# A change to a kernel

A Trainium2 kernel in Tile. Each change is traced through the code before it is run; then its result is given, and at the end why.

## The inputs

From the reference program:

~~~python
D_MODEL = 1024
BATCH = 1
SEQ = 1024
DEPTH = 1
DEC_BATCH = 8
DEC_SEQ = 8
PAST_LEN = 8192
PAGE_SIZE = 128
MIX_WIDTH = D_MODEL
W_A = MIX_WIDTH // 4
W_B = MIX_WIDTH // 4
W_C = MIX_WIDTH // 4
W_D = MIX_WIDTH - W_A - W_B - W_C
CONV_W = 4
RG_HEADS = 4
RG_HD = W_A // RG_HEADS
RG_C = 8.0
SSD_HEAD_DIM = 64
SSD_HEADS = W_B // SSD_HEAD_DIM
SSD_GROUPS = 2
SSD_STATE = 64
SSD_CHUNK = 64
SSD_BC = SSD_GROUPS * SSD_STATE
SSD_CONV_CH = W_B + 2 * SSD_BC
GDN_HEAD_DIM = 64
GDN_HEADS = W_C // GDN_HEAD_DIM
GDN_CHUNK = 64
GDN_CONV_CH = 3 * W_C
S5_GROUP = 16
S5_GROUPS = W_D // S5_GROUP
S5_STATE = 64
ALPHA = (2.0 * DEPTH) ** 0.25
BETA_OUT = (8.0 * DEPTH) ** -0.25
IN_SPLITS = (W_A, W_A,
             SSD_CONV_CH, SSD_HEADS, W_B,
             GDN_CONV_CH, GDN_HEADS, GDN_HEADS, W_C,
             W_D, W_D)
IN_COLS = sum(IN_SPLITS)
kernel_name = "hybrid_rglru_ssd_gdn_s5_step"
F32 = jnp.float32
_first_inputs = setup_inputs
_narrow_inputs = setup_inputs
~~~

The reference program's inputs, by name, type and shape:

~~~text
x_prompt: float32 [1, 1024, 1024]
x_sample: float32 [8, 8, 1024]
cache_rglru_conv: float32 [1, 8, 3, 256]
state_rglru: float32 [1, 8, 256]
cache_ssd_conv: float32 [1, 8, 3, 512]
state_ssd: float32 [1, 8, 4, 64, 64]
cache_gdn_conv: float32 [1, 8, 3, 768]
state_gdn: float32 [1, 8, 4, 64, 64]
state_s5_re: float32 [1, 8, 16, 64]
state_s5_im: float32 [1, 8, 16, 64]
w_in: float32 [1, 1024, 2828]
w_out: float32 [1, 1024, 1024]
ln_g: float32 [1, 1024]
ln_b: float32 [1, 1024]
rg_conv_w: float32 [1, 4, 256]
rg_conv_b: float32 [1, 256]
rg_gate_a_w: float32 [1, 4, 64, 64]
rg_gate_a_b: float32 [1, 256]
rg_gate_x_w: float32 [1, 4, 64, 64]
rg_gate_x_b: float32 [1, 256]
rg_lambda: float32 [1, 256]
ssd_conv_w: float32 [1, 4, 512]
ssd_conv_b: float32 [1, 512]
ssd_dt_bias: float32 [1, 4]
ssd_a_log: float32 [1, 4]
ssd_d: float32 [1, 4]
ssd_norm_w: float32 [1, 256]
gdn_conv_w: float32 [1, 4, 768]
gdn_conv_b: float32 [1, 768]
gdn_dt_bias: float32 [1, 4]
gdn_a_log: float32 [1, 4]
gdn_norm_w: float32 [1, 64]
s5_lambda_re: float32 [1, 16, 64]
s5_lambda_im: float32 [1, 16, 64]
s5_log_dt: float32 [1, 16]
s5_b_re: float32 [1, 16, 64, 16]
s5_b_im: float32 [1, 16, 64, 16]
s5_c_re: float32 [1, 16, 16, 64]
s5_c_im: float32 [1, 16, 16, 64]
s5_d: float32 [1, 256]
s5_glu_w: float32 [1, 256, 256]
s5_glu_b: float32 [1, 256]
~~~

## The kernel

This version passes the check below. Parts that the changes do not touch are left out, as marked.

~~~python
import math
from contextlib import ExitStack
import concourse.bass as bass
import concourse.tile as tile
from concourse import mybir
from concourse._compat import with_exitstack
F32 = mybir.dt.float32
F32R = mybir.dt.float32r
F16 = mybir.dt.float16
BF = mybir.dt.bfloat16
I32 = mybir.dt.int32
AF = mybir.ActivationFunctionType
OP = mybir.AluOpType
AX = mybir.AxisListType.X
PS = bass.MemoryType.PSUM
DR = bass.MemoryType.DRAM
P = 128
NP = 1024
NS = 64
T = NP + NS
CL = NP + 88
SW = CL + 3
NB = 8
ALPHA = 2.0 ** 0.25
BLOCKS = ((0, 320), (320, 704), (704, 1088))
C_AX, C_AG, C_XBC, C_DT, C_BG, C_QKV, C_BD, C_CG, C_DU, C_DG = (
    0, 256, 512, 1024, 1028, 1284, 2052, 2060, 2316, 2572)
def seqs(ap):
    return ap.rearrange("p (b e) -> p b e", e=11)
def toks(ap):
    return ap.rearrange("p (b e) -> p b e", e=8)
@with_exitstack
def hybrid_step(ctx, tc, I, O, dbg=None):
# ... lines 34 to 37 left out
    V = nc.vector
    G = nc.gpsimd
    tt, ts, stt = V.tensor_tensor, V.tensor_scalar, V.scalar_tensor_tensor
    I = {k: v[0] if k not in ("x_prompt", "x_sample") else v for k, v in I.items()}
    con = ctx.enter_context(tc.tile_pool(name="con", bufs=1))
    xp = ctx.enter_context(tc.tile_pool(name="xp", bufs=1))
    wp = ctx.enter_context(tc.tile_pool(name="wp", bufs=4))
    sm = ctx.enter_context(tc.tile_pool(name="sm", bufs=8))
    bp = ctx.enter_context(tc.tile_pool(name="bp", bufs=2))
    cs = ctx.enter_context(tc.tile_pool(name="cs", bufs=6))
    cc = ctx.enter_context(tc.tile_pool(name="cc", bufs=2))
    dp_ = tc.tile_pool(name="dp", bufs=11, reuse_waits="tile")
    dp = dp_.__enter__()
    pg = ctx.enter_context(tc.tile_pool(name="pg", bufs=2, space=PS))
    pm = ctx.enter_context(tc.tile_pool(name="pm", bufs=3, space=PS))
    dr = ctx.enter_context(tc.tile_pool(name="dr", bufs=1, space=DR))
    uid = [0]
    def nm(s):
        uid[0] += 1
        return f"{s}_{uid[0]}"
    def const(shape, dt=F32, name="c"):
        n = nm(name)
        return con.tile(shape, dt, name=n, tag=n)
    def early(shape, dt=F32, name="c"):
        n = nm(name)
        return dp.tile(shape, dt, name=n, tag=n, bufs=1)
    def strip(pool, dt=F32, name="s"):
        return pool.tile([P, SW], dt, name=nm(name), tag="s")
    def tmp(name="t", dt=F32):
        return bp.tile([P, 256], dt, name=nm(name), tag="t")
    def small(shape, dt=F32, name="m"):
        n = 4 * math.prod(shape[1:])
        return sm.tile(shape, dt, name=nm(name), tag="m%d" % n, bufs={144: 5, 72: 1, 64: 4, 48: 2}.get(n, 8))
    banks = {"b": 2, "i": 3, "s": 1}
    turn = [0]
    def bank(name="p", tag="b"):
        if tag == "e":
            tag = "bisibi"[turn[0] % 6]
            turn[0] += 1
        return pm.tile([P, 512], F32, name=nm(name), tag=tag, bufs=banks[tag])
    def run(g):
        for _ in g:
            pass
    def merge(*streams):
        live = [[g, 0.0, w] for g, w in streams]
        while live:
            e = min(live, key=lambda e: e[1] / e[2])
            try:
                c = next(e[0])
                e[1] += c
                yield c
            except StopIteration:
                live.remove(e)
    def dump(name, ap):
        if dbg is not None and name in dbg:
            nc.sync.dma_start(dbg[name], ap)
    def bc(ap, n):
        return ap.unsqueeze(2).to_broadcast([ap.shape[0], ap.shape[1], n])
    def row(a):
        return a.rearrange("(o d) -> o d", o=1)
    xs2 = I["x_sample"].rearrange("b j d -> (b j) d")
    xp2 = I["x_prompt"][0]
    def load_x(i, x):
        n = NS if i == 0 else P
        nc.sync.dma_start(x[:n, :1024], xs2 if i == 0 else xp2[P * (i - 1):P * i])
        return x, n
    w_in = I["w_in"].rearrange("(k p) e -> p k e", p=P)
    lo_eng = [V]
    def load_w(parts, kn=4, pool=None):
        n = sum(b - a for a, b in parts)
        his, los = [], []
        if pool is not None:
            kp = 8 if 8 * n <= SW else 4
            big = [[strip(pool, F32R, name=nm_)[:, :kp * n].rearrange("p (k n) -> p k n", k=kp) for _ in range(8 // kp)] for nm_ in ("wh", "wl")]
        for k0 in range(0, 8, kn):
            wr = wp.tile([P, 536], F32, name=nm("wr"), tag="wr", bufs=2)
# ... lines 114 to 118 left out
            if pool is None:
                hv_, lv = (wp.tile([P, 536], F32R, name=nm(t), tag=t)[:, :kn * n].rearrange("p (k n) -> p k n", k=kn) for t in ("wh", "wl"))
# ... lines 121 to 139 left out
    def add_rows(key, src, n, w):
        rows[key] = at[0]
        G.dma_start(prm[at[0]:at[0] + n, :w], src)
        at[0] += n
# ... lines 144 to 162 left out
    xh = xp.tile([P, 8, T], F32R, name="xh", tag="xh")
    xl = xp.tile([P, 8, T], F32R, name="xl", tag="xl")
    def x_tile(i):
        x, n = load_x(i, strip(cs, name="x"))
        c0 = 0 if i == 0 else NS + P * (i - 1)
        for q in range(2):
            px = bank("px", "e")
            pv = px.rearrange("p (k t) -> p k t", k=4)
            for k in range(4):
                kk = 4 * q + k
                tr(pv[:, k, :n], x[:n, kk * P:(kk + 1) * P], idf[:n, :n])
            act(xh[:, 4 * q:4 * q + 4, c0:c0 + n], pv[:, :, :n], AF.Copy)
            tt(xl[:, 4 * q:4 * q + 4, c0:c0 + n], pv[:, :, :n], xh[:, 4 * q:4 * q + 4, c0:c0 + n].bitcast(F32), OP.subtract)
    pcol = const([P, off[6]], F32, "pcol")
    def columns():
        pps = bank("pps", "e")
        for t in range(6):
            tr(pps[:, off[t]:off[t + 1]], prm[:nrow[t], t * P:(t + 1) * P], idf[:nrow[t], :nrow[t]])
        V.tensor_copy(pcol, pps[:, :off[6]])
        for t0, r0, r1_ in ((0, 0, 5), (2, 0, 5), (4, 0, 5), (0, n768, n768 + 5), (2, n768, n768 + 5), (0, n512, nhalf)):
            z = pcol[:, off[t0]:off[t0 + 2]].rearrange("p (t r) -> p t r", t=2)[:, :, r0:r1_]
            ts(z, z, 0.5, None, op0=OP.mult)
        act(nega, hv[:, 8:16], AF.Exp)
        ts(nega, nega, -1.0, None, op0=OP.mult)
    nega = const([P, 8], F32, "nega")
    tiles_of = {"gdn_conv_w": 6, "ssd_conv_w": 4, "rg_conv_w": 2}
    def col(key, i):
        j, t = divmod(i, tiles_of.get(key, 6))
        c = off[t] + rows[key] + j
        return pcol[:, c:c + 1]
    def cached(key, i):
        c = off[i] + rows[key]
        return pcol[:, c:c + 24].rearrange("p (b e) -> p b e", e=3)
    def gemm_block(w, a, b, evac):
        whi, wlo = w
        ps = pg.tile([P, 512], F32, name=nm("pg"), tag="g")
        o = ps[:, :b - a]
        for k in range(8):
            mm(o, whi[k], xh[:, k, a:b], start=(k == 0), stop=False)
            mm(o, whi[k], xl[:, k, a:b], start=False, stop=False)
            mm(o, wlo[k], xh[:, k, a:b], start=False, stop=(k == 7))
        evac(a, b, o)
    def gemm_ch(c0, evac):
        w = load_w([(c0, c0 + P)])
        for a, b in BLOCKS:
            gemm_block(w, a, b, evac)
            yield 3.7
    flip = [0]
    def copy_out(dst, src):
        flip[0] += 1
        if flip[0] % 4:
            act(dst, src, AF.Copy)
        else:
            V.tensor_copy(dst, src)
    def gemm_strip(c0, key, i, pool):
        s = strip(pool, name="z")
        G.memset(s[:, 0:3], 0.0)
        G.tensor_copy(seqs(s[:, 1027:SW])[:, :, 0:3], cached(key, i))
        def evac(a, b, o):
            if a == 0:
                copy_out(seqs(s[:, 1027:SW])[:, :, 3:11], toks(o[:, :NS]))
                copy_out(s[:, 3:3 + b - NS], o[:, NS:])
            else:
                copy_out(s[:, 3 + a - NS:3 + b - NS], o)
        yield from gemm_ch(c0 + P * i, evac)
        return s
    def conv(s, wkey, bkey, i, nt):
        acc = strip(cc, name="acc")
        act(acc[:, :CL], s[:, :CL], AF.Identity, bias=col(bkey, i), scale=col(wkey, i))
        for j in range(1, 4):
            stt(acc[:, :CL], s[:, j:j + CL], col(wkey, j * nt + i), acc[:, :CL], OP.mult, OP.add)
        return acc
    def keep_tail(s, dst):
        G.tensor_copy(dst[:, 0:3], s[:, 1024:1027])
        G.tensor_copy(dst[:, 3:27].rearrange("p (b e) -> p b e", e=3), seqs(s[:, 1027:SW])[:, :, 8:11])
    def silu_compact(s, acc):
        a0, s0 = seqs(acc[:, NP:CL])[:, :, 3:11], toks(s[:, 0:NS])
        act(s0, a0, AF.Tanh)
        act(s[:, NS:T], acc[:, :NP], AF.Tanh)
        stt(s0, s0, 1.0, a0, OP.add, OP.mult)
        stt(s[:, NS:T], s[:, NS:T], 1.0, acc[:, :NP], OP.add, OP.mult)
    def new_tails():
        return tmp("tails")[:, :162].rearrange("p (t e) -> p t e", e=27)
    def store_tails(gt, nt, oi):
        t = 0
        while t < nt:
            n = min(2, nt - t)
            pt = bank("pt")
            for j in range(n):
                tr(pt[:27, j * P:(j + 1) * P], gt[:, t + j], idf)
            o = tmp("tl")
            copy_out(o[:27, :n * P], pt[:27, :n * P])
            nc.sync.dma_start(O[oi][0, 0, :, t * P:(t + n) * P], o[0:3, :n * P])
            nc.sync.dma_start(O[oi + 8][0].rearrange("b r c -> (b r) c")[:, t * P:(t + n) * P], o[3:27, :n * P])
            t += n
# ... lines 258 to 295 left out
    def rsqrt_fine(o, x, n):
        b = small([P, n], name="b")
        V.tensor_copy(b, x.bitcast(I32))
        ts(b, b, -0.5, 1597463007.0, op0=OP.mult, op1=OP.add)
        y = small([P, n], I32, name="y")
        V.tensor_copy(y, b)
        y = y.bitcast(F32)
        for i in range(4):
            tt(b, y, y, OP.mult)
            tt(b, b, x, OP.mult)
            ts(b, b, -0.5, 1.5, op0=OP.mult, op1=OP.add)
            tt(o if i == 3 else y, y, b, OP.mult)
    ud_d = [dr.tile([P, 8, 136], F32, name=f"dud{i}", tag=f"dud{i}") for i in range(2)]
    def load_s5():
        for i, key in enumerate(("ssd_dt_bias", "gdn_dt_bias", "ssd_a_log", "gdn_a_log", "ssd_d")):
            nc.sync.dma_start(hv[:, 4 * i:4 * i + 4], row(I[key]).to_broadcast([P, 4]))
        for j, key in enumerate(("s5_lambda_re", "s5_lambda_im")):
            nc.sync.dma_start(s5in[:8, j * P:(j + 1) * P], I[key].rearrange("(q g) n -> q (g n)", g=2))
        nc.sync.dma_start(s5in[:8, 256:258], I["s5_log_dt"].rearrange("(q g) -> q g", g=2))
        for j, key in enumerate(("s5_c_re", "s5_c_im")):
            for g in range(2):
                nc.sync.dma_start(s5in[:, 258 + j * P + g * 64:258 + j * P + g * 64 + 64], I[key].rearrange("(q g) i n -> g q i n", g=2)[g])
        nc.sync.dma_start(s5in[:, 514:770], row(I["s5_d"]).to_broadcast([P, 256]))
        for j, key in enumerate(("state_s5_re", "state_s5_im")):
            nc.sync.dma_start(s5in[:64, 770 + j * P:770 + (j + 1) * P], I[key].rearrange("b (q g) n -> (b q) (g n)", g=2))
    def u_tiles():
# ... lines 322 to 334 left out
        for i in range(2):
            nc.sync.dma_start(ud_d[i], us[i])
            U = strip(dp, name="U")[:, :T].rearrange("p (g c) -> p g c", g=8)
# ... lines 338 to 341 left out
    bg_d = dr.tile([9, P, 256], F32, name="bgd", tag="bgd")
    def gemm_tok():
        whi, wlo = load_w([(C_DT, C_DT + 260), (C_BD, C_BD + 8)], 2, cs)
        for i in range(9):
            c0 = 0 if i == 0 else NS + P * (i - 1)
            ps = pg.tile([P, 512], F32, name=nm("pg"), tag="g")
            o = ps[:, :268]
            for k in range(8):
                mm(o, xh[:, k, c0:c0 + P], whi[k], start=(k == 0), stop=False)
                mm(o, xl[:, k, c0:c0 + P], whi[k], start=False, stop=False)
                mm(o, xh[:, k, c0:c0 + P], wlo[k], start=False, stop=(k == 7))
            z = strip(cs, name="bg")
            t, g = z[:, :268], z[:, 268:524]
            act(t, o, AF.Copy)
# ... lines 356 to 360 left out
    def decays(x, bias, na):
        xb = small([P, 9, 4], name="xb")
        tt(xb, x, bias.rearrange("p (o h) -> p o h", o=1).to_broadcast([P, 9, 4]), OP.add)
        d = softplus(xb.rearrange("p a b -> p (a b)"), 36)
        dt = const([P, 9, 4], F32, "dt")
        V.tensor_copy(dt.rearrange("p a b -> p (a b)"), d)
        da = small([P, 9, 4], name="da")
        tt(da, dt, na.rearrange("p (o h) -> p o h", o=1).to_broadcast([P, 9, 4]), OP.mult)
        daf = da.rearrange("p a b -> p (a b)")
        ps = bank("ac")
        mm(ps[:, 4:36], tri, daf[:, 4:36], start=True, stop=True)
        mm(ps[:, 0:4], tris, daf[:, 0:4], start=True, stop=True)
        mm(ps[:, 44:76], ones, daf[:, 4:36], start=True, stop=True)
        mm(ps[:, 40:44], seqm, daf[:, 0:4], start=True, stop=True)
        ac = const([P, 9, 4], F32, "ac")
        acf = ac.rearrange("p a b -> p (a b)")
        V.tensor_copy(acf, ps[:, 0:36])
        nac = const([P, 9, 4], F32, "nac")
        nacf = nac.rearrange("p a b -> p (a b)")
        ts(nacf, acf, -1.0, None, op0=OP.mult)
        ea = const([P, 9, 4], F32, "ea")
        act(ea, ac, AF.Exp)
        el = const([P, 9, 4], F32, "el")
        act(el.rearrange("p a b -> p (a b)"), ps[:, 40:76], AF.Exp)
        ed = const([P, 9, 4], F32, "ed")
        tt(ed.rearrange("p a b -> p (a b)"), ps[:, 40:76], nacf, OP.add)
        act(ed, ed, AF.Exp)
        return dt, ac, nac, ea, el, ed
    def chunk_cols(ti):
        return (0, NS) if ti == 0 else (NS + P * (ti - 1), P)
    magic = 1.5 * 2.0 ** 23
    yd_d = [dr.tile([P, 8, 136], F32, name=f"ydd{i}", tag=f"ydd{i}") for i in range(2)]
    zd_d = [dr.tile([P, T], F32, name=f"zdd{i}", tag=f"zdd{i}") for i in range(2)]
    def s5(dp):
        def dk(name):
            return dp.tile([P, 512], F32, name=nm(name), tag="k", bufs=4)
        def dt_(name):
            return dp.tile([P, 512], F32, name=nm(name), tag="w", bufs=4)
        def cmul(o, a, b, sh, e0=V, e1=V, conj=False):
            n = math.prod(sh)
            d = {1: "p (a) -> p a", 2: "p (a b) -> p a b", 3: "p (a b c) -> p a b c"}[len(sh)]
            kw = dict(zip("abc", sh))
            for j, (u, v, op) in enumerate((((a[0], b[0]), (a[1], b[1]), OP.add if conj else OP.subtract),
                                            ((a[0], b[1]), (a[1], b[0]), OP.subtract if conj else OP.add))):
                x, y = (dt_("cm")[:, :n].rearrange(d, **kw) for _ in range(2))
                e0.tensor_tensor(x, *u, OP.mult)
                e1.tensor_tensor(y, *v, OP.mult)
                e0.tensor_tensor(o[j], x, y, op)
# ... lines 409 to 462 left out
        def pr2(t, a, b):
            return t[:, 0, a:b], t[:, 1, a:b]
# ... lines 465 to 492 left out
        u4 = small([P, 2, 8], name="u4")
        cmul((u4[:, 0], u4[:, 1]), (u2[:, 0], u2[:, 1]), (u2[:, 0], u2[:, 1]), [8])
        u8 = early([P, 2, 8], F32, "u8")
        cmul((u8[:, 0], u8[:, 1]), (u4[:, 0], u4[:, 1]), (u4[:, 0], u4[:, 1]), [8])
        sq = small([P, 2, 8], name="sq")
        tt(sq, u8, u8, OP.mult)
        nr = small([P, 8], name="nr")
        tt(nr, sq[:, 0], sq[:, 1], OP.add)
        ts(nr, nr, -0.5, 1.5, op0=OP.mult, op1=OP.add)
        for j in range(2):
            tt(u8[:, j], u8[:, j], nr, OP.mult)
        ck = dk("ck")
        ctr = ck[:, 0:384].rearrange("p (r m) -> p r m", r=3)
        pc = bank("s5c", "e")
        for j in range(2):
            tr(pc[:, j * P:(j + 1) * P], s5in[:, 258 + j * P:258 + (j + 1) * P], idf)
        V.tensor_copy(ctr[:, 0:2], pc[:, :256].rearrange("p (a b) -> p a b", a=2))
        ts(ctr[:, 2], pc[:, P:256], -1.0, None, op0=OP.mult)
        drow = s5in[:, 514:770]
        kk = dk("kk")
        kst, dm = kk[:, :256], kk[:, 256:]
        G.affine_select(dm.rearrange("p (g i) -> p g i", i=16), drow.rearrange("p (g i) -> p g i", i=16), pattern=[[0, 16], [1, 16]],
                        compare_op=OP.is_equal, fill=0.0, base=112, channel_multiplier=-1)
        kv = kst.rearrange("p (q g i) -> p q g i", q=8, g=2)
        dv = dm.rearrange("p (q g i) -> p q g i", q=8, g=2)
        hin = early([P, 2, 64], F32, "hin")
        ph = bank("hin", "e")
        for j, key in enumerate(("state_s5_re", "state_s5_im")):
            tr(ph[:, j * 64:(j + 1) * 64], s5in[:64, 770 + j * P:770 + (j + 1) * P], idf[:64, :64])
        V.tensor_copy(hin, ph[:, :P].rearrange("p (a b) -> p a b", a=2))
        sf = early([P, 2, 72], F32, "sf")
        cd = dk("cd").rearrange("p (r q g i) -> p r q g i", r=2, q=8, g=2)
        G.memset(cd, 0.0)
        for r_ in range(2):
            for g in range(2):
                sl = slice(g * 64, (g + 1) * 64)
                G.tensor_copy(cd[sl, r_, :, g], ctr[sl, 2 * r_].rearrange("p (q i) -> p q i", i=16))
        def sums(hf):
            q0 = 4 * hf
            ab = strip(dp, name="ab")[:, :1024].rearrange("p (r q s j) -> p r q s j", r=2, q=4, s=8)
            pe = [pwr[:, r_, q0:q0 + 4].unsqueeze(3).to_broadcast([P, 4, 8, 16]) for r_ in range(2)]
            be = [bb[:, r_, q0:q0 + 4].unsqueeze(2).to_broadcast([P, 4, 8, 16]) for r_ in range(2)]
            cmul((ab[:, 0], ab[:, 1]), pe, be, [4, 8, 16])
            abf = ab.rearrange("p r q s j -> p r q (s j)")
            lg = strip(dp, name="lg")[:, :1024].rearrange("p (r q m) -> p r q m", r=2, q=4)
            for r_ in range(2):
                pl = bank("lg", "e")
                for q in range(4):
                    tr(pl[:, q * P:(q + 1) * P], abf[:, r_, q], idf)
                act(lg[:, r_].rearrange("p q m -> p (q m)"), pl, AF.Copy)
            pkk = bank("kst", "e")[:, :P].rearrange("p (q m) -> p q m", q=4)
            for q in range(4):
                for r_ in range(2):
                    mm(pkk[:, q], abf[:, r_, q], cd[:, r_, q0 + q].rearrange("p g i -> p (g i)"), start=(r_ == 0), stop=(r_ == 1))
            tt(kv[:, q0:q0 + 4].rearrange("p q g i -> p q (g i)"), pkk, dv[:, q0:q0 + 4].rearrange("p q g i -> p q (g i)"), OP.add)
            return lg
        def lags(hf):
            tz = strip(dp, name="tz")[:, :1024].rearrange("p (g t i) -> p g t i", g=8, t=8)
            for tp in range(2):
                pt = bank("tz", "e")
                for j in range(4):
                    t = 4 * tp + j
                    mm(pt[:, j * P:(j + 1) * P], wid[:, 16 * (7 - t):16 * (7 - t) + P], kst[:, hf * P:(hf + 1) * P], start=True, stop=True)
                act(tz[:, :, 4 * tp:4 * tp + 4], pt.rearrange("p (t g i) -> p g t i", t=4, g=8), AF.Copy)
            return tz
        def outs(hf):
            q0 = 4 * hf
            lo = strip(dp, name="lo")[:, :1024].rearrange("p (r q t i) -> p r q t i", r=2, q=4, t=8)
            pa = [pwa[:, r_, q0:q0 + 4].unsqueeze(3).to_broadcast([P, 4, 8, 16]) for r_ in range(2)]
            ce = [ctr[:, r_].rearrange("p (q i) -> p q i", i=16)[:, q0:q0 + 4].unsqueeze(2).to_broadcast([P, 4, 8, 16]) for r_ in range(3)]
            n = [4, 8, 16]
            for j, (u, v) in enumerate((((pa[0], ce[0]), (pa[1], ce[1])), ((pa[0], ce[2]), (pa[1], ce[0])))):
                x, y = (dt_("cm").rearrange("p (a b c) -> p a b c", a=4, b=8) for _ in range(2))
                G.tensor_tensor(x, *u, OP.mult)
                G.tensor_tensor(y, *v, OP.mult)
                G.tensor_tensor(lo[:, j], x, y, OP.subtract)
            return lo.rearrange("p r q t i -> p r q (t i)")
        def table(hf):
            q0 = 4 * hf
            tab = strip(dp, name="tab")[:, :1024].rearrange("p (r q c) -> p r q c", r=2, q=4)
            for j in range(2):
                (V if hf == 0 else G).tensor_copy(tab[:, j, :, 0], u8[:, j, q0:q0 + 4])
            s = 1
            while s < P:
                cmul(tuple(tab[:, j, :, s:2 * s] for j in range(2)), tuple(tab[:, j, :, 0:s] for j in range(2)),
                     tuple(tab[:, j, :, s - 1:s].to_broadcast([P, 4, s]) for j in range(2)), [4, s], *((V, V) if hf == 0 else (G, G)))
                s *= 2
            return tab[:, 0], tab[:, 1]
        def half_run(hf, U, lg, lo, tz, tab):
            q0 = 4 * hf
            g_ = strip(dp, name="G")[:, :T].rearrange("p (r q c) -> p r q c", r=2, q=4)
            for q in range(4):
                pv = bank("G", "e")[:, :272].rearrange("p (r c) -> p r c", r=2)
                for r_ in range(2):
                    for g in range(2):
                        mm(pv[g * 64:(g + 1) * 64, r_], lg[:, r_, q, g * 64:(g + 1) * 64], U[:, 2 * q + g], start=True, stop=True)
                act(g_[:, :, q], pv, AF.Copy)
            gp = g_[:, :, :, 8:]
            gd = strip(dp, name="gd")[:, :1024].rearrange("p (r q c) -> p r q c", r=2, q=4)
            cmul((gd[:, 0], gd[:, 1]), tab, (gp[:, 0], gp[:, 1]), [4, P], V, V, conj=True)
            for q in range(4):
                for r_ in range(2):
                    V.tensor_tensor_scan(gd[:, r_, q], mag8[:, q0 + q:q0 + q + 1].to_broadcast([P, P]), gd[:, r_, q], 0.0, OP.mult, OP.add)
            H = strip(dp, name="H")[:, :1096].rearrange("p (r q c) -> p r q c", r=2, q=4)
            V.memset(H[:, :, :, 8:9], 0.0)
            for r_ in range(2):
                V.tensor_copy(H[:, r_, :, 0:8], hin[:, r_].rearrange("p (b q) -> p q b", q=8)[:, q0:q0 + 4])
            cmul((H[:, 0, :, 9:], H[:, 1, :, 9:]), tab, (gd[:, 0], gd[:, 1]), [4, P], V, V)
            for r_ in range(2):
                V.tensor_copy(sf[:, r_, 64 + q0:64 + q0 + 4], H[:, r_, :, 136])
            a8 = tuple(bc(pw[:, r_, 8, q0:q0 + 4], 8) for r_ in range(2))
            hs = dt_("hs")[:, :64].rearrange("p (r q b) -> p r q b", r=2, q=4)
            cmul((hs[:, 0], hs[:, 1]), a8, (H[:, 0, :, 0:8], H[:, 1, :, 0:8]), [4, 8])
            for r_ in range(2):
                tt(sf[:, r_, 0:64].rearrange("p (b q) -> p q b", q=8)[:, q0:q0 + 4], hs[:, r_], g_[:, r_, :, 0:8], OP.add)
            ys = strip(dp, name="ys")[:, :T].rearrange("p (g c) -> p g c", g=8)
            tzf = tz.rearrange("p g t i -> p g (t i)")
            ysv = ys.rearrange("p (q g) c -> p g q c", g=2)
            for q in range(0, 4, 2):
                pv = [bank("y", "e")[:, :272].rearrange("p (q c) -> p q c", q=2) for _ in range(2)]
                for j in range(2):
                    for g2 in range(2):
                        mm(pv[g2][:, j], tzf[:, 2 * (q + j) + g2], U[:, 2 * (q + j) + g2], start=True, stop=False)
                    for r_ in range(2):
                        for g2 in range(2):
                            sl = slice(g2 * 64, (g2 + 1) * 64)
                            mm(pv[g2][:, j], lo[sl, r_, q + j], H[sl, r_, q + j, 0:136], start=False, stop=(r_ == 1))
                for g2 in range(2):
                    act(ysv[:, g2, q:q + 2], pv[g2], AF.Gelu)
            nc.sync.dma_start(yd_d[hf], ys)
            yt = strip(dp, name="yt")[:, :T].rearrange("p (t c) -> p t c", t=8)
            for g in range(8):
                nc.sync.dma_start(yt[g * 16:(g + 1) * 16], yd_d[hf][:, g].rearrange("(t i) c -> i t c", i=16))
            return yt.rearrange("p t c -> p (t c)")
        yield
        U0, U1 = U_
        lg0 = sums(0)
        lg1 = sums(1)
        tab0 = table(0)
        tz0 = lags(0)
        lo0 = outs(0)
        y0 = half_run(0, U0, lg0, lo0, tz0, tab0)
        tab1 = table(1)
        tz1 = lags(1)
        lo1 = outs(1)
        y1 = half_run(1, U1, lg1, lo1, tz1, tab1)
        pt = bank("sf", "e")
        for r_ in range(2):
            tr(pt[:72, r_ * P:(r_ + 1) * P], sf[:, r_], idf)
        o = tmp("sfo")
        V.tensor_copy(o[:72], pt[:72, :256])
        for r_ in range(2):
            nc.sync.dma_start(O[16 + r_][0].rearrange("b (q g) n -> (b q) (g n)", g=2), o[:64, r_ * P:(r_ + 1) * P])
            nc.sync.dma_start(O[8 + r_][0, 0].rearrange("(q g) n -> q (g n)", g=2), o[64:72, r_ * P:(r_ + 1) * P])
        yield
        glu = strip(dp, name="glu")[:, :512].rearrange("p (k f) -> p k f", k=2)
        nc.sync.dma_start(glu, I["s5_glu_w"].rearrange("(k p) f -> p k f", p=P))
        yts = (y0, y1)
        for f in range(2):
            s = strip(dp, name="sg")
            for a, b in BLOCKS:
                pb = bank("glu", "e")
                for k in range(2):
                    mm(pb[:, :b - a], glu[:, k, f * P:(f + 1) * P], yts[k][:, a:b], start=(k == 0), stop=(k == 1))
                act(s[:, a:b], pb[:, :b - a], AF.Tanh, bias=col("s5_glu_b", f), scale=0.5)
            stt(s[:, :T], s[:, :T], 1.0, yts[f], OP.add, OP.mult)
            nc.sync.dma_start(zd_d[f], s[:, :T])
    def gammas(wk, ti, ac, nac, heads, ptag, stag, bufs):
        n = NS if ti == 0 else P
        pr_ = bank("gam", ptag)
        pv = pr_[:n, :4 * n].rearrange("p (h t) -> p h t", h=4)
        neg = negs if ti == 0 else negp
        mm(pv, idb[:n, :n], neg.unsqueeze(1).to_broadcast([n, 4, n]), start=True, stop=False)
        for j, h in enumerate(heads):
            mm(pv[:, j], ac[:n, ti, h:h + 1].to_broadcast([n, n]), idf[:n, :n], start=False, stop=(j == 3), is_transpose=True)
        g = wk.tile([P, 4, P], F32, name=nm("gam"), tag=stag, bufs=bufs)
        for j, h in enumerate(heads):
            act(g[:n, j, :n], pv[:, j], AF.Exp, bias=nac[:n, ti, h:h + 1])
        return g
    def h4(z):
        return z.rearrange("p (h d) -> p h d", h=4)
    HO = (0, 2, 1, 3)
    def norms(tiles):
        ps = bank("ssq")
        pv = ps[:, :36].rearrange("p (c h) -> p c h", h=4)
        for hp, s in enumerate(tiles):
            z = strip(cc, name="sq")
            act(z[:, :T], s[:, :T], AF.Square)
            for ti in range(9):
                c0, n = chunk_cols(ti)
                mm(pv[:, ti, 2 * hp:2 * hp + 2], z[:, c0:c0 + P], half, start=True, stop=True)
        w = small([P, 36], name="ssq")
        ts(w, ps[:, :36], eps6, None, op0=OP.add)
        r = const([P, 9, 4], F32, "rn")
        rsqrt_fine(r.rearrange("p a b -> p (a b)"), w, 36)
        return r
    def gdn(wk, up, q, k, v, rk, rq):
        def r1(name, tag="r", bufs=3):
            return wk.tile([P, 256], F32, name=nm(name), tag=tag, bufs=bufs)
        def f16(name, tag, n, bufs):
            return wk.tile([P, n], F16, name=nm(name), tag=tag, bufs=bufs)
        dt, ac, nac, ea, el, ed = dec_c
        beta = const([P, 9, 4], F32, "beta")
        act(beta, raw[:, :, 4:8], AF.Tanh, scale=0.5)
        ts(beta, beta, 0.5, 0.5, op0=OP.mult, op1=OP.add)
        nea = const([P, 9, 4], F32, "nea")
        ts(nea, ea, -1.0, None, op0=OP.mult)
        rq2 = const([P, 9, 4], F32, "rq2")
        tt(rq2, rq, rq, OP.mult)
        ts(rq2, rq2, 1.0 / 4096, None, op0=OP.mult)
        rq8 = const([P, 9, 4], F32, "rq8")
        ts(rq8, rq, 0.125, None, op0=OP.mult)
        ah, al, tb, yb = (wk.tile([P, 4, P], F16, name=t, tag=t) for t in ("ah", "al", "tb", "yb"))
        for t in (ah, al, tb, yb):
            G.memset(t, 0.0)
        S = const([P, 2, P], F32, "S")
        V.memset(S, 0.0)
        def prep(ti):
            c0, n = chunk_cols(ti)
            c = slice(c0, c0 + n)
            pk = bank("kt", "i")
            for hp in range(2):
                tr(pk[:n, hp * P:(hp + 1) * P], k[hp][:, c], idf)
            for hp in range(2):
                tr(pk[:n, (2 + hp) * P:(3 + hp) * P], v[hp][:, c], idf)
            kh = r1("kh", "kh", 1)
            vt = r1("vt", "vk", 3)
            act(vt[:n], pk[:n, 256:], AF.Copy)
            tt(h4(kh[:n]), h4(pk[:n, :256]), bc(rk[:n, ti], 64), OP.mult)
            yield 0.4
            kd = r1("kd", "vk", 3)
            G.tensor_tensor(h4(kd[:n]), h4(kh[:n]), bc(ed[:n, ti], 64), OP.mult)
            gam = gammas(wk, ti, ac, nac, HO, "i", "g", 2)
            yield 0.6
            pT = bank("khT", "i")
            for hp in range(2):
                tr(pT[:, hp * n:(hp + 1) * n], kh[:n, hp * P:(hp + 1) * P], idf[:n, :n])
            for hp in range(2):
                copy_out(k[hp][:, c], pT[:, hp * n:(hp + 1) * n])
            yield 0.2
            A = wk.tile([P, 4, P], F32, name=nm("A"), tag="g", bufs=2)
            Pm = wk.tile([P, 4, P], F32, name=nm("Pm"), tag="py", bufs=3)
            pb = [bank("kq", "i")[:n, :4 * n].rearrange("p (y z t) -> p y z t", y=2, z=2) for _ in range(2)]
            for y, rhs in enumerate((k, q)):
                for hp in range(2):
                    for hh in range(2):
                        sl = slice(hh * 64, hh * 64 + 64)
                        mm(pb[hh][:, y, hp], k[hp][sl, c], rhs[hp][sl, c], start=True, stop=True)
            yield 1.7
            for hh in range(2):
                for hp in range(2):
                    h = 2 * hp + hh
                    stt(A[:n, 2 * hh + hp, :n], pb[hh][:, 0, hp], beta[:n, ti, h:h + 1], gam[:n, 2 * hh + hp, :n], OP.mult, OP.mult)
                tt(Pm[:n, 2 * hh:2 * hh + 2, :n], pb[hh][:, 1], gam[:n, 2 * hh:2 * hh + 2, :n], OP.mult)
            G.affine_select(A[:n, :, :n], A[:n, :, :n], pattern=[[0, 4], [1, n]], compare_op=OP.not_equal, fill=1.0, base=0, channel_multiplier=-1)
            yield 0.1
            return dict(ti=ti, n=n, c=c, vt=vt, kd=kd, A=A, P=Pm)
        def invert(d):
            n, A = d["n"], d["A"]
            nb = n // 64
            lo, hi = slice(0, 64), slice(64, P)
# ... lines 754 to 759 left out
            def pk(z):
                return z.rearrange("p (h t) -> p h t", h=4)
            def spread(dst, src):
                for s in blocks:
                    V.tensor_copy(dst[s, :, s], src[s])
# ... lines 765 to 767 left out
            X = Y = None
            for l in range(3 if n == NS else 6):
# ... lines 770 to 779 left out
                XY = f16("XY", "XY", 512, 2)
# ... lines 781 to 785 left out
                X, Y = pk(XY[:, :256]), pk(XY[:, 256:])
# ... lines 787 to 799 left out
            Yf = wk.tile([P, 4, P], F32, name=nm("Yf"), tag="py", bufs=3)
# ... lines 801 to 820 left out
        def state(d):
# ... lines 822 to 824 left out
            R = vt
            if not first:
                if ti == 0:
                    KS = [h4(bank("ks", t)[:n, :256]) for t in "sb"]
# ... lines 829 to 834 left out
                    sqm = wk.tile([P, 4, P], F32, name=nm("sqm"), tag="g", bufs=2).rearrange("p h t -> p (h t)").rearrange("p (b e j) -> p b e j", b=8, e=8)
# ... lines 836 to 838 left out
                    for hp in range(2):
                        for y, src in enumerate((k, q)):
                            msk = wk.tile([P, 4, P], F32, name=nm("mk"), tag="g", bufs=2).rearrange("p h t -> p (h t)").rearrange("p (b t) -> p b t", b=8)
# ... lines 842 to 854 left out
                R = r1("R")
# ... lines 856 to 864 left out
            W = r1("W")
            tt(h4(W)[:n], h4(pw_[:n, :256]), bc(beta[:n, ti], 64), OP.mult)
            yield 0.8
            if ti == 0:
                for hp in range(2):
# ... lines 870 to 876 left out
                    for hh in range(2):
                        h = 2 * hp + hh
                        wm = wk.tile([P, 4, P], F32, name=nm("wm"), tag="g", bufs=2).rearrange("p h t -> p (h t)").rearrange("p (b v) -> p b v", b=8)
# ... lines 880 to 927 left out
        def make(ti):
            ds[ti] = yield from prep(ti)
            yield from invert(ds[ti])
        def tail(ti):
            st = state(ds[ti])
            yield next(st)
            if ti:
                yield from finish(ds[ti - 1])
            yield from st
        seq = tuple(range(9))
        yield from make(0)
        for ti, nx in zip(seq, seq[1:] + (None,)):
            if nx is None:
                yield from tail(ti)
                yield from finish(ds[ti])
            else:
                yield from merge((tail(ti), 3.5), (make(nx), 9.0))
        po = tmp("Sout")[:, :P].rearrange("p (z v) -> p z v", z=2)
        for hh in range(2):
# ... lines 947 to 949 left out
    def ssd(wk, up, x, BT, CT):
        def r1(name):
            return wk.tile([P, 256], F32, name=nm(name), tag="b1", bufs=5)
        def g2(name):
            return wk.tile([P, 4, P], F32, name=nm(name), tag="b2", bufs=2)
# ... lines 955 to 963 left out
        def chunk(ti):
# ... lines 965 to 981 left out
            if last:
                yield from finish(*last.pop())
            pcb = [bank("cb0"), bank("cb1")]
            for g in range(2):
                sl = slice(g * 64, g * 64 + 64)
                mm(pcb[g][:n, :n], BT[sl, c], CT[sl, c], start=True, stop=True)
            M = g2("M")
# ... lines 989 to 1074 left out
                pe = bank("els")
                mm(pe[:, 0:8], e, sel0, start=True, stop=True)
                els = small([P, 8], name="els")
                V.tensor_copy(els, pe[:, 0:8])
                bm = g2("bm").rearrange("p h t -> p (h t)").rearrange("p (b n) -> p b n", b=8)
                tt(bm[:NS], bt[:NS, g * 64:g * 64 + 64].unsqueeze(1).to_broadcast([NS, 8, 64]), bc(selq, 64), OP.mult)
                ps = bank("hs")
                mm(ps, xw[:NS, g * P:(g + 1) * P], bm[:NS].rearrange("p b n -> p (b n)"), start=True, stop=True)
                G.tensor_tensor(st[:, g], st[:, g], bc(els, 64), OP.mult)
                tt(st[:, g], st[:, g], ps.rearrange("p (b n) -> p b n", b=8), OP.add)
                nc.sync.dma_start(O[13][0].rearrange("b (g hh) p n -> g (hh p) b n", hh=2)[g], st[:, g])
        for ti in range(9):
            yield from chunk(ti)
        yield from finish(*last.pop())
        pt = bank("hT")
        tr(pt[:, :P], Hs.rearrange("p h d -> p (h d)"), idf)
        o = tmp("ho")
        V.tensor_copy(o[:, :P], pt[:, :P])
        for g in range(2):
            nc.sync.dma_start(O[5][0, 0].rearrange("(g hh) p n -> g (hh p) n", hh=2)[g], o[:, g * 64:(g + 1) * 64])
    def rglru(wk, up, xc, out):
        gw = wk.tile([P, 4, P], F32, name=nm("gw"), tag="b2", bufs=2).rearrange("p (j i) m -> p j i m", j=2)
        G.memset(gw, 0.0)
        for j, key in enumerate(("rg_gate_a_w", "rg_gate_x_w")):
            for i in range(2):
                for hh in range(2):
                    sl = slice(hh * 64, hh * 64 + 64)
                    nc.sync.dma_start(gw[sl, j, i, sl], I[key][2 * i + hh])
        nl = small([P, 2], name="nl")
        ts(nl, pcol[:, rows["rg_lambda"]:rows["rg_lambda"] + off[1] + 1:off[1]], -1.0, None, op0=OP.mult)
        spl = softplus(nl, 2)
        c4 = const([P, 2, 2], F32, "c4")
        ts(c4[:, 0], spl, -4.0, None, op0=OP.mult)
        ts(c4[:, 1], spl, 4.0, None, op0=OP.mult)
        hf = small([P, 2, 9], name="hfin")
        for i in range(2):
            r, g = strip(up, name="r"), strip(up, name="gi")
            for j, dst in enumerate((r, g)):
                for a in range(0, CL, 384):
                    b = min(CL, a + 384)
                    pb = bank("rg")
                    mm(pb[:, :b - a], gw[:, j, i], xc[i][:, a:b], start=True, stop=True)
                    act(dst[:, a:b], pb[:, :b - a], AF.Tanh, bias=col(("rg_gate_a_b", "rg_gate_x_b")[j], i), scale=0.5)
                yield 2.0
            stt(g[:, :CL], g[:, :CL], 1.0, xc[i][:, :CL], OP.add, OP.mult)
            a_ = xc[i]
            act(a_[:, :CL], r[:, :CL], AF.Exp, scale=c4[:, 0, i:i + 1], bias=c4[:, 0, i:i + 1])
            act(r[:, :CL], r[:, :CL], AF.Tanh, scale=c4[:, 1, i:i + 1], bias=c4[:, 1, i:i + 1])
            q = strip(up, name="aq")
            G.tensor_tensor(q[:, :CL], a_[:, :CL], a_[:, :CL], OP.mult)
            stt(r[:, :CL], q[:, :CL], 1.0, r[:, :CL], OP.add, OP.mult)
            act(r[:, :CL], r[:, :CL], AF.Sqrt, scale=0.25)
            tt(g[:, :CL], g[:, :CL], r[:, :CL], OP.mult)
            G.memset(seqs(a_[:, NP:CL])[:, :, 2], 0.0)
            G.tensor_copy(seqs(g[:, NP:CL])[:, :, 2], pcol[:, off[i] + rows["state_rglru"]:off[i] + rows["state_rglru"] + 8])
            V.tensor_tensor_scan(q[:, :CL], a_[:, :CL], g[:, :CL], 0.0, OP.mult, OP.add)
            G.tensor_copy(hf[:, i, 0:1], q[:, NP - 1:NP])
            G.tensor_copy(hf[:, i, 1:9], seqs(q[:, NP:CL])[:, :, 10])
            out.append(q)
            yield 0.1
        pt = bank("hf")
        for i in range(2):
            tr(pt[:9, i * P:(i + 1) * P], hf[:, i], idf)
        o = tmp("hfo")
        V.tensor_copy(o[:9], pt[:9, :256])
        nc.sync.dma_start(O[3][0], o[0:1])
        nc.sync.dma_start(O[11][0], o[1:9])
    U_ = []
    u_run, s5_run = u_tiles(), s5(dp)
    next(u_run)
    next(s5_run)
    run(u_run)
    gemm_tok()
    tri = early([P, P], F32, "tri")
    ts(tri, it, 0, None, op0=OP.is_ge)
    idh = const([P, P], F16, "idh")
    V.tensor_copy(idh, idf)
    idb = const([P, P], BF, "idb")
    V.tensor_copy(idb, idf)
    idp = const([P, 64], F16, "idp")
    for b in range(2):
        V.tensor_copy(idp[b * 64:(b + 1) * 64], idf[b * 64:(b + 1) * 64, b * 64:(b + 1) * 64])
    ones = early([P, P], F32, "ones")
    V.memset(ones, 1.0)
    seqm = early([P, P], F32, "seqm")
    sv = seqm.rearrange("p (b j) -> p b j", j=8)
    ov = ones.rearrange("p (b j) -> p b j", j=8)
    G.affine_select(sv, ov, pattern=[[-8, 16], [0, 8]], compare_op=OP.is_ge, fill=0.0, base=0, channel_multiplier=1)
    G.affine_select(sv, sv, pattern=[[8, 16], [0, 8]], compare_op=OP.is_ge, fill=0.0, base=7, channel_multiplier=-1)
    tris = early([P, P], F32, "tris")
    tt(tris, tri, seqm, OP.mult)
    negp = const([P, P], BF, "negp")
    negs = const([NS, NS], BF, "negs")
    ts(negp, tri, -1.0, 1e30, op0=OP.add, op1=OP.mult)
    ts(negs, tris[:NS, :NS], -1.0, 1e30, op0=OP.add, op1=OP.mult)
    lev = const([P, 6, 64], BF, "lev")
    G.memset(lev, 0.0)
    for l in range(6):
        m = 1 << l
        nb = 64 // (2 * m)
        for b in range(2):
            v = lev[b * 64:(b + 1) * 64, l].rearrange("p (b h i) -> p b h i", h=2, i=m)[:, :, 0]
            G.memset(v, -1.0)
            G.affine_select(v, v, pattern=[[-2 * m, nb], [0, m]], compare_op=OP.is_ge, fill=0.0, base=-m, channel_multiplier=1)
            G.affine_select(v, v, pattern=[[2 * m, nb], [0, m]], compare_op=OP.is_ge, fill=0.0, base=2 * m - 1, channel_multiplier=-1)
    half = const([P, 2], F32, "half")
    V.memset(half, 0.0)
    V.memset(half[:64, 0:1], 1.0)
    V.memset(half[64:, 1:2], 1.0)
    selq = const([NS, NB], F32, "selq")
    V.tensor_copy(selq, seqm[:NS, 0:NS:8])
    sel0 = const([NS, NB], F32, "sel0")
    V.tensor_copy(sel0, idf[:NS, 0:NS:8])
    mexp = const([P, 4], F32, "mexp")
    V.memset(mexp, -0.5)
    next(s5_run)
    columns()
    run(s5_run)
    dec_c = decays(raw[:, :, 8:12], hv[:, 4:8], nega[:, 4:8])
    dec_b = decays(raw[:, :, 0:4], hv[:, 0:4], nega[:, 0:4])
    dp_.__exit__(None, None, None)
    def conv_of(s, wkey, bkey, i, nt, tails, silu=True):
        acc = conv(s, wkey, bkey, i, nt)
        keep_tail(s, tails[:, i])
        if silu:
            silu_compact(s, acc)
        return s if silu else acc
    def conv_in(c0, key, wkey, bkey, i, nt, pool, tails, silu=True):
        s = yield from gemm_strip(c0, key, i, pool)
        return conv_of(s, wkey, bkey, i, nt, tails, silu)
    tails = new_tails()
    z, rn = {}, []
    def in_c():
        for i in (2, 3, 0, 1, 4, 5):
            z[i] = yield from conv_in(C_QKV, "cache_gdn_conv", "gdn_conv_w", "gdn_conv_b", i, 6, cs, tails)
            if i in (1, 3):
                rn.append(norms((z[i - 1], z[i])))
        store_tails(tails, 6, 6)
    run(in_c())
    q, k, v = (z[0], z[1]), (z[2], z[3]), (z[4], z[5])
    up = ctx.enter_context(tc.tile_pool(name="up", bufs=8, reuse_waits="tile"))
    wk = ctx.enter_context(tc.tile_pool(name="wk", bufs=1, reuse_waits="tile"))
    done = set()
    mix = [None] * 8
    def gate(c0, pool):
        g = strip(pool, name="gate")
        def evac(a, b, o):
            act(g[:, a:b], o, AF.Tanh, scale=0.5)
            stt(g[:, a:b], g[:, a:b], 1.0, o, OP.add, OP.mult)
        yield from gemm_ch(c0, evac)
        return g
    def side():
        lo_eng[0] = V
        bw_ = tc.tile_pool(name="bw", bufs=1, reuse_waits="tile")
        bw = bw_.__enter__()
        tails, xc, zb = new_tails(), [], []
        for i in range(2):
            xc.append((yield from conv_in(C_AX, "cache_rglru_conv", "rg_conv_w", "rg_conv_b", i, 2, up, tails, silu=False)))
        store_tails(tails, 2, 2)
        def ahead():
            for i in range(4):
                zb.append((yield from gemm_strip(C_XBC, "cache_ssd_conv", i, up)))
        hA = []
        yield from merge((rglru(bw, up, xc, hA), 30.0), (ahead(), 44.0))
        for i in range(2):
            g = yield from gate(C_AG + P * i, up)
            stt(toks(g[:, :NS]), toks(g[:, :NS]), 0.5, seqs(hA[i][:, NP:CL])[:, :, 3:11], OP.mult, OP.mult)
            stt(g[:, NS:T], g[:, NS:T], 0.5, hA[i][:, :NP], OP.mult, OP.mult)
            mix[i] = g
        tails = new_tails()
        for i in range(4):
            conv_of(zb[i], "ssd_conv_w", "ssd_conv_b", i, 4, tails)
            yield 0.0
        store_tails(tails, 4, 4)
        yield from merge((ssd(bw, up, zb[0:2], zb[2], zb[3]), 40.0), (gates_cd(), 44.0))
        mix[2:4] = zb[0:2]
        bw_.__exit__(None, None, None)
        yield from project()
    gc = [None] * 2
    def gates_cd():
        for i in range(2):
            g = yield from gate(C_DG + P * i, up)
            y = strip(cc, name="yD")
            nc.sync.dma_start(y[:, :T], zd_d[i])
            gv = g[:, :T].rearrange("p (c t) -> p c t", t=8)
            stt(gv, gv, 0.25, y[:, :T].rearrange("p (t c) -> p c t", t=8), OP.mult, OP.mult)
            mix[6 + i] = g
        for i in range(2):
            gc[i] = yield from gate(C_CG + P * i, cc)
    def project():
        xq = ctx.enter_context(tc.tile_pool(name="xq", bufs=2, reuse_waits="tile"))
        woh = xp.tile([P, 8, 1024], F32R, name="woh", tag="xh")
        wol = xp.tile([P, 8, 1024], F32R, name="wol", tag="xl")
        w_out = I["w_out"].rearrange("(k p) e -> p k e", p=P)
        def w_half(e):
            for k_ in range(8):
                tag = ("wr", "wh", "wl", "wr", "wh", "wl", "wh", "wl")[k_]
                wr = wp.tile([P, 536], F32, name=nm("wo"), tag=tag, bufs=2 if tag == "wr" else 4)[:, :512]
                nc.sync.dma_start(wr, w_out[:, k_, e])
                act(woh[:, k_, e], wr, AF.Copy)
                tt(wol[:, k_, e], wr, woh[:, k_, e].bitcast(F32), OP.subtract)
        w_half(slice(0, 512))
        lnp = []
        for key in ("ln_g", "ln_b"):
            t = strip(up, name="ln")[:, :1024]
            nc.sync.dma_start(t, row(I[key]).to_broadcast([P, 1024]))
            lnp.append(t)
        for i in range(9):
            c0, n = chunk_cols(i)
            c = slice(c0, c0 + n)
            y = xq.tile([P, 1024], F32, name=nm("y"), tag="y")
            load_x(i, y)
            while i not in done:
                yield 0.5
            for j in range(2):
                stt(v[j][:, c], v[j][:, c], 1.0, gc[j][:, c], OP.mult, OP.mult)
            mh, ml = [], []
            for k0 in (0, 4):
                h_, l_ = (wp.tile([P, 536], F32R, name=nm(t), tag=t)[:, :4 * n].rearrange("p (k n) -> p k n", k=4) for t in ("wh", "wl"))
                for k_ in range(4):
                    m = (v[k0 + k_ - 4] if k0 + k_ in (4, 5) else mix[k0 + k_])[:, c]
                    act(h_[:, k_], m, AF.Copy)
                    tt(l_[:, k_], m, h_[:, k_].bitcast(F32), OP.subtract)
                    mh.append(h_[:, k_])
                    ml.append(l_[:, k_])
            if i == 0:
                w_half(slice(512, 1024))
            st = small([P, 2, 6], name="bn")
            for hf in range(2):
                ps = pg.tile([P, 512], F32, name=nm("pg"), tag="g")
                e = slice(hf * 512, hf * 512 + 512)
                for k_ in range(8):
                    mm(ps[:n], mh[k_], woh[:, k_, e], start=(k_ == 0), stop=False)
                    mm(ps[:n], mh[k_], wol[:, k_, e], start=False, stop=False)
                    mm(ps[:n], ml[k_], woh[:, k_, e], start=False, stop=(k_ == 7))
                stt(y[:n, e], y[:n, e], ALPHA, ps[:n], OP.mult, OP.add)
                V.bn_stats(st[:n, hf], y[:n, e])
                yield 5.2
            mv = small([P, 2], name="mv")
            V.bn_aggr(mv[:n], st[:n])
            v1 = small([P, 1], name="v1")
            ts(v1[:n], mv[:n, 1:2], 1e-5, None, op0=OP.add)
            rs = small([P, 1], name="rs")
            G.tensor_tensor(rs[:n], v1[:n], mexp[:n, 0:1], OP.pow)
            dst = O[1].rearrange("b j d -> (b j) d") if i == 0 else O[0][0, P * (i - 1):P * i]
            if i < 8:
                nb = small([P, 1], name="nb")
                stt(nb[:n], mv[:n, 0:1], -1.0, rs[:n], OP.mult, OP.mult)
                act(y[:n], y[:n], AF.Identity, bias=nb[:n], scale=rs[:n])
                G.tensor_tensor(y[:n], y[:n], lnp[0][:n], OP.mult)
                G.tensor_tensor(y[:n], y[:n], lnp[1][:n], OP.add)
                nc.sync.dma_start(dst, y[:n])
            else:
                for e in (slice(0, 512), slice(512, 1024)):
                    stt(y[:, e], y[:, e], mv[:, 0:1], lnp[0][:, e], OP.subtract, OP.mult)
                for e in (slice(0, 512), slice(512, 1024)):
                    stt(y[:, e], y[:, e], rs, lnp[1][:, e], OP.mult, OP.add)
                    nc.sync.dma_start(dst[:, e], y[:, e])
    run(merge((gdn(wk, up, q, k, v, *rn), 130.0), (side(), 280.0)))
_INS = ['x_prompt', 'x_sample', 'cache_rglru_conv', 'state_rglru', 'cache_ssd_conv', 'state_ssd', 'cache_gdn_conv',
        'state_gdn', 'state_s5_re', 'state_s5_im', 'w_in', 'w_out', 'ln_g', 'ln_b', 'rg_conv_w', 'rg_conv_b',
        'rg_gate_a_w', 'rg_gate_a_b', 'rg_gate_x_w', 'rg_gate_x_b', 'rg_lambda', 'ssd_conv_w', 'ssd_conv_b',
        'ssd_dt_bias', 'ssd_a_log', 'ssd_d', 'ssd_norm_w', 'gdn_conv_w', 'gdn_conv_b', 'gdn_dt_bias', 'gdn_a_log',
        'gdn_norm_w', 's5_lambda_re', 's5_lambda_im', 's5_log_dt', 's5_b_re', 's5_b_im', 's5_c_re', 's5_c_im',
        's5_d', 's5_glu_w', 's5_glu_b']
def _states(n):
    return [(1, n, 3, 256), (1, n, 256), (1, n, 3, 512), (1, n, 4, 64, 64), (1, n, 3, 768), (1, n, 4, 64, 64), (1, n, 16, 64), (1, n, 16, 64)]
_OUTS = [(1, 1024, 1024), (8, 8, 1024)] + _states(1) + _states(8)
def kernel(**inputs):
    import numpy as _np
    import concourse.bacc as _bacc
    from concourse.bass_utils import run_bass_kernel_spmd as _run
    nc = _bacc.Bacc("TRN2", target_bir_lowering=False, num_devices=1)
    arrays, ins, outs = {}, {}, []
    for name in _INS:
        a = _np.ascontiguousarray(inputs[name])
        arrays[f"in_{name}_dram"] = a
        ins[name] = nc.dram_tensor(f"in_{name}_dram", a.shape, mybir.dt.from_np(a.dtype), kind="ExternalInput").ap()
    for i, shape in enumerate(_OUTS):
        outs.append(nc.dram_tensor(f"out_{i}_dram", shape, F32, kind="ExternalOutput").ap())
# ... lines 1355 to 1359 left out
~~~

## The check

Each version is built for the chip and then run in the instruction-level simulator with its race detector on. The run must end, and the outputs must be finite and agree with the reference within bounds. A version can fail by a data race, a semaphore race, a deadlock, NaN or inf, wrong values, a read of memory that it has not written, or a refusal by the build. The simulator fills memory that was never written with NaN and refuses most reads of bytes that still belong to an earlier tile. Tile gives a tile its slot at its first write; tiles of one tag take their slots in the order in which the code first writes them, while other ready work may be reordered; a deadlock over slots is found when the kernel is built. The race detector takes semaphore waits and drains, with what follows from them, as order. Queue order serves between TensorE's matmuls and transposes, except in the row-tile case below; on another engine it does not order a compute instruction's write after an earlier compute instruction's read, whatever the distance. It also counts as data races, when nothing orders them, two engines on one PSUM bank and 32-partition quadrant, reads included; two matmuls from different row tiles of one tiling mode into one bank and quadrant; and two Pool instructions in which different Q7 cores both read or both write the same 16 partitions, the cores being counted from each operand's start partition. A wait on an engine's compute instruction covers its earlier compute instructions. Most reads of SBUF or PSUM bytes last written under another tensor's name are refused, padding included.

## Change 1, to the kernel above

~~~diff
--- before.py
+++ after.py
@@ -605,6 +605,7 @@
             cmul((hs[:, 0], hs[:, 1]), a8, (H[:, 0, :, 0:8], H[:, 1, :, 0:8]), [4, 8])
             for r_ in range(2):
                 tt(sf[:, r_, 0:64].rearrange("p (b q) -> p q b", q=8)[:, q0:q0 + 4], hs[:, r_], g_[:, r_, :, 0:8], OP.add)
+            yield
             ys = strip(dp, name="ys")[:, :T].rearrange("p (g c) -> p g c", g=8)
             tzf = tz.rearrange("p g t i -> p g (t i)")
             ysv = ys.rearrange("p (q g) c -> p g q c", g=2)
@@ -631,11 +632,11 @@
         tab0 = table(0)
         tz0 = lags(0)
         lo0 = outs(0)
-        y0 = half_run(0, U0, lg0, lo0, tz0, tab0)
+        y0 = yield from half_run(0, U0, lg0, lo0, tz0, tab0)
         tab1 = table(1)
         tz1 = lags(1)
         lo1 = outs(1)
-        y1 = half_run(1, U1, lg1, lo1, tz1, tab1)
+        y1 = yield from half_run(1, U1, lg1, lo1, tz1, tab1)
         pt = bank("sf", "e")
         for r_ in range(2):
             tr(pt[:72, r_ * P:(r_ + 1) * P], sf[:, r_], idf)
@@ -1187,6 +1188,15 @@
     V.tensor_copy(sel0, idf[:NS, 0:NS:8])
     mexp = const([P, 4], F32, "mexp")
     V.memset(mexp, -0.5)
+    z, early_z = {}, (2, 3, 0, 1, 4, 5)
+    def strip_c(i):
+        z[i] = yield from gemm_strip(C_QKV, "cache_gdn_conv", i, cs)
+    next(s5_run)
+    for i in early_z[:0]:
+        run(strip_c(i))
+    next(s5_run)
+    for i in early_z[0:2]:
+        run(strip_c(i))
     next(s5_run)
     columns()
     run(s5_run)
@@ -1203,10 +1213,12 @@
         s = yield from gemm_strip(c0, key, i, pool)
         return conv_of(s, wkey, bkey, i, nt, tails, silu)
     tails = new_tails()
-    z, rn = {}, []
+    rn = []
     def in_c():
         for i in (2, 3, 0, 1, 4, 5):
-            z[i] = yield from conv_in(C_QKV, "cache_gdn_conv", "gdn_conv_w", "gdn_conv_b", i, 6, cs, tails)
+            if i not in z:
+                yield from strip_c(i)
+            conv_of(z[i], "gdn_conv_w", "gdn_conv_b", i, 6, tails)
             if i in (1, 3):
                 rn.append(norms((z[i - 1], z[i])))
         store_tails(tails, 6, 6)
~~~

### Trace

1. The diff, hunk by hunk.
- Hunk 1: a bare `yield` inside `half_run`, after the `sf` sums and before `ys`. It turns `half_run` into a generator. It adds no buffer.
- Hunk 2: `y0` and `y1` now come through `yield from half_run(...)`. U, lg, lo, tz, tab, g_ and H in pool `dp` stay live over the pause.
- Hunk 3: `z`, `early_z` and `strip_c` are defined before the S5 tail. Two more `next(s5_run)` calls are added, and `strip_c(2)` and `strip_c(3)` run there. These touch pool `cs` tag "s", pool `wp`, PSUM pool `pg` tag "g", and a read of `pcol`.
- Hunk 4: `z` is no longer made in `rn = []`. `in_c` builds only the missing strips and calls `conv_of` directly.

2. Do the generator steps still line up with the calls? The yields of `s5` are now:
- Y1, before `U0, U1 = U_`
- Y2, in `half_run(0)`
- Y3, in `half_run(1)`
- Y4, after the `sf` stores

The early `next(s5_run)` beside `next(u_run)` reaches Y1. The first added `next` reaches Y2 and `early_z[:0]` is empty. The second added `next` reaches Y3, and strips 2 and 3 follow. The old `next(s5_run)` reaches Y4, then `columns()` runs, then `run(s5_run)` runs the GLU part. All four yields are consumed, none is skipped, and the GLU's `col("s5_glu_b", f)` is still traced after `columns()`. The counts match.

3. Is the return value kept? `half_run` ends with `return yt.rearrange("p t c -> p (t c)")`, and `yield from` hands that to `y0` or `y1`. `yts = (y0, y1)` therefore holds access patterns as before.

4. Does the pause disturb the `dp` slots or the "e" turn of `bank`? Between Y3 and the resume, only `gemm_strip` runs. It takes `strip(cs)`, `load_w` with `pool=None` (tiles of `wp`), and `pg.tile(... tag="g")`. None of these is a `dp` strip or a `bank("...", "e")`, so `turn[0]` and the order of first writes in `dp` are the same as before. Part of `load_w` is left out and is not guessed at.

5. Slots of `cs` tag "s", bufs=6. Earlier users are the `x_tile` strips, the four weight strips of `gemm_tok` (8 * 268 = 2144 > 1115, so kp = 4, two each for wh and wl) and the `bg` strips. All of those are traced before strips 2 and 3. `z` then holds at most six strips: 2 and 3 early, and 0, 1, 4 and 5 from `in_c`. That equals the six slots, and nothing printed between them takes a `cs` strip. In the printed lines, the older occupants have no reader that comes after the new strips, so no cycle over slots shows.

6. PSUM of the new GEMMs. `pg` has 2 buffers. `BLOCKS` gives widths 320, 384 and 384, each under 512 fp32, so each fits one bank. `xh` and `xl` are complete before this point, since `gemm_tok` has already read every column 0 to 1087. The evacuations use ScalarE or VectorE from PSUM into SBUF fp32. The operands are legal.

7. What does `gemm_strip` read besides `xh`, `xl` and the weights? The lines are:
`G.memset(s[:, 0:3], 0.0)`
`G.tensor_copy(seqs(s[:, 1027:SW])[:, :, 0:3], cached(key, i))`
and `cached` returns `pcol[:, c:c + 24]` with `c = off[i] + rows[key]`. With SW = 1115 the destination is 88 columns, viewed as 8 x 11, of which e = 0..2 is written. For i = 2 the source is `pcol` from `off[2] + rows["cache_gdn_conv"]`, 24 columns. For i = 3 it starts at `off[3] + rows[...]`. The indices are in range, since the passing code reads the same ones later.

8. Who writes those bytes of `pcol`, under that name, before this read? `pcol = const([P, off[6]], F32, "pcol")` only declares the tile. The printed writers are inside `columns()`: `V.tensor_copy(pcol, pps[:, :off[6]])`, then the in-place halvings `ts(z, z, 0.5, ...)`. Calling `const` writes nothing. The one printed call of `columns()` stands after the third `next(s5_run)` of this stretch, while `run(strip_c(i))` for i = 2 stands before it. In trace order:
- `next` to Y3
- GpSimd copy of `pcol` into strip 2
- GEMM of channel block 2
- the same for strip 3
- `next` to Y4
- `columns()`, the first write of `pcol`

9. Could dependency tracking move the read behind the write? Tile tracks dependencies from access history in program order. The copy comes first, so the later `V.tensor_copy(pcol, ...)` is a write after that read and must wait for it. The edge fixes the wrong order rather than mending it. A slot is given at the first write, so at the copy `pcol` has neither a slot nor data.

10. Could the bad columns be overwritten before use? `evac` for a == 0 writes `seqs(...)[:, :, 3:11]` and `s[:, 3:3 + b - NS]`, and later blocks write up to 3 + 1088 - 64 = 1027. Columns e = 0..2 of each of the 8 sequences are touched by neither. `in_c` sees `i in z` and does not rebuild strips 2 and 3. `conv` then reads `s[:, j:j + CL]`, cache columns included, so the unwritten values would reach k of the sample sequences and later the norms. Any NaN would be downstream of the read.

11. The other strips: 0, 1, 4 and 5 are built in `in_c`, after `columns()`, so their `cached` reads are good. `conv_of` for 2 and 3 uses `col(...)` only after `columns()`. The `prm` rows feeding `columns()` come from lines partly left out. That changes nothing here, because the faulty read is of `pcol` and not of `prm`.

12. Names: `z` is filled at the outer level and `in_c` only indexes it. `strip_c` closes over the same dictionary, and `tails` is made before `in_c`. `conv_of` is defined before use. No name error shows.

13. Weighing. The pauses in S5, the `cs` slots and the PSUM use close. The read of `pcol` by the GpSimd copy in `gemm_strip` for i = 2 precedes its only printed writer on every schedule, and it is met before any convolution could spread NaN. The forecast is a read of never-written memory, raised at that copy. A refusal by the builder over the same unwritten tile is a lesser possibility.

Verdict before the run: it reads memory that it has not written, or goes out of bounds (chance of passing: 3 in 100).

### Result

The version read memory that it had not written, or went out of bounds.

~~~text
RuntimeError: Attempt to read data for sbuf tensor pcol_7_117 (id: 14) accessed memory that's uninitialized
~~~

## Trying a fix

Step 8 found this fault: `pcol_7_117` in the message is the tile `pcol`, which `cached(key, i)` reads while strip 2 is built. The repair must trace `columns()` before `run(strip_c(i))`. Placing it directly before the `early_z[0:2]` loop keeps both early strips; `early_z[:0]` reads nothing.

~~~diff
--- before.py
+++ after.py
@@ -1196,8 +1196,8 @@
         run(strip_c(i))
     next(s5_run)
+    columns()
     for i in early_z[0:2]:
         run(strip_c(i))
     next(s5_run)
-    columns()
     run(s5_run)
     dec_c = decays(raw[:, :, 8:12], hv[:, 4:8], nega[:, 4:8])
~~~

The copy and the halvings now write `pcol` before strips 2 and 3 read it, and `col("s5_glu_b", f)` still follows. The `s5in` reads before the first pause suggest that `load_s5` has already loaded `hv` too. `columns()` takes one "e" bank earlier, which shifts only the later S5 banks, and none is held over the pause. The left-out `prm` and `load_w` lines are the remaining risk, with a hidden slot cycle behind them. A pass is likely. Chance of passing: 88 in 100.

The patched version passed the check.

The patched version passed, which confirms that tracing `columns()` before strips 2 and 3 suffices; it was not run on a chip. The patch cures the fault and keeps the pauses and both early strips. It gives up only the late place of `columns()`, whose "e" bank is now taken before the four `y` banks of the second half and the `sf` bank. The turns of the GLU's banks stay as they were. A call before the loop over `early_z[:0]` would also come before both strips. That `load_s5` comes earlier rested on left-out lines.

## Why change 1 failed

The rule that decides comes from the check's statement: a version fails by a read of memory that it has not written. Tile orders accesses as traced, so a writer traced later waits for the read and cannot supply it. In the passing kernel every `gemm_strip` was traced after `columns()`, which protected the same line.

On a chip (not run) the copy would take whatever SBUF held. `evac` never overwrites those 24 columns per strip, and `conv` uses them as history of the sample sequences, so k would be wrong there: real harm by the code.

The trace in hindsight. The forecast was right and by the true cause. Step 8 decided it, listing the copy before the first write of `pcol`; step 9 showed that the tracked edge keeps that order, and step 10 that nothing overwrites the columns. Recounted: 1115 - 1027 = 88 = 8 x 11; 8 * 268 = 2144; last evacuated column bound 3 + 1088 - 64 = 1027; four yields, all consumed. Step 1 is wrong in one point: of the tiles it lists as live over the pause, the half that pauses no longer reads its `lg`, `tab` and `g_`; only `U`, `lo`, `tz` and `H` are read after it. This did not touch the verdict. The result settles step 13's doubt about a build refusal: the read was refused in the run. Steps 4 and 5 rest partly on unseen lines of `load_w` and `gemm_tok`; the pass of the patched version, with the same pauses and early strips, bears out that neither causes a fault.

To carry over. When GEMM or strip work is moved earlier between generator pauses, list every side operand its helper reads, such as the cached columns of `pcol`, and check that the call that first writes them is traced before the new position.
